# A change to a kernel

A Trainium2 kernel in Tile. Each change is traced through the code before it is run; then its result is given, and at the end why.

## The inputs

From the reference program:

~~~python
D_MODEL = 2048
BATCH = 1
SEQ = 512
DEPTH = 1
CHUNK = 64
D_MIX = D_MODEL
D_CONV = D_MIX // 2
CONV_GROUPS = 8
CONV_WIDTH = 3
D_GLA_V = D_MIX - D_CONV
GLA_HEADS = 4
GLA_DV = D_GLA_V // GLA_HEADS
GLA_DK = GLA_DV // 2
D_GLA_K = GLA_HEADS * GLA_DK
GATE_RANK = 16
GATE_NORMALIZER = 16.0
D_FF = 4 * D_MODEL
EPS = 1e-6
IN_SIZES = (D_CONV, D_CONV, D_CONV, D_GLA_K, D_GLA_K, D_GLA_V, D_GLA_V, GATE_RANK)
D_IN = sum(IN_SIZES)
kernel_name = "hymba_conv_gla_sqrelu_block"
_drawn_inputs = setup_inputs
def setup_inputs(seed: int = 0) -> dict:
    key = jax.random.key(seed)
    ks = jax.random.split(key, 14)
    f32 = jnp.float32
    nrm = lambda k, shape, s: jax.random.normal(k, shape, f32) * s
    gain = lambda k, shape: 1.0 + 0.02 * jax.random.normal(k, shape, f32)
    return {
        "x": jax.random.normal(ks[0], (BATCH, SEQ, D_MODEL), f32),
        "norm1_g": gain(ks[1], (DEPTH, D_MODEL)),
        "w_in": nrm(ks[2], (DEPTH, D_MODEL, D_IN), D_MODEL ** -0.5),
        "w_gate_up": nrm(ks[3], (DEPTH, GATE_RANK, D_GLA_K), GATE_RANK ** -0.5),
        "b_gate": nrm(ks[4], (DEPTH, D_GLA_K), 0.1),
        "conv_w": nrm(ks[5], (DEPTH, D_CONV, CONV_WIDTH), CONV_WIDTH ** -0.5),
        "conv_norm_g": gain(ks[6], (DEPTH, D_CONV)),
        "gla_norm_g": gain(ks[7], (DEPTH, GLA_DV)),
        "w_out": nrm(ks[8], (DEPTH, D_MIX, D_MODEL), D_MIX ** -0.5),
        "norm2_g": gain(ks[9], (DEPTH, D_MODEL)),
        "w_ff1": nrm(ks[10], (DEPTH, D_MODEL, D_FF), D_MODEL ** -0.5),
        "w_ff2": nrm(ks[11], (DEPTH, D_FF, D_MODEL), D_FF ** -0.5),
        "norm_f_g": gain(ks[12], (D_MODEL,)),
    }
def setup_inputs(seed=0):
    import zlib
    import numpy as np
    out = dict(_drawn_inputs(seed))
    spreads = {}
    factors = {'b_gate': 3.608,
     'conv_norm_g': 4.672,
     'gla_norm_g': 7.89,
     'norm2_g': 3.511,
     'norm_f_g': 2.913}
    for name, (base, spread) in spreads.items():
        noise = np.random.default_rng([zlib.crc32(name.encode()), seed]).standard_normal(out[name].shape)
        drawn = base * np.exp(spread * noise) if base else spread * noise
        out[name] = __import__('jax').numpy.asarray(drawn.astype(out[name].dtype))
    for name, factor in factors.items():
        out[name] = (out[name] * factor).astype(out[name].dtype)
    return out
~~~

## The kernel

This version passes the check below. Parts that the changes do not touch are left out, as marked.

~~~python
from contextlib import ExitStack, nullcontext
import concourse.bass as bass
import concourse.tile as tile
from concourse import mybir
from concourse.masks import make_identity
from concourse._compat import with_exitstack
F32 = mybir.dt.float32
F32R = mybir.dt.float32r
AF = mybir.ActivationFunctionType
ALU = mybir.AluOpType
PSUM = bass.MemoryType.PSUM
P = 128
SEQ = 512
D = 2048
NT = SEQ // P
KT = D // P
D_CONV = 1024
NG = 8
HEADS = 4
DK = 128
DV = 256
CHUNK = 64
NCHUNK = SEQ // CHUNK
RANK = 16
D_FF = 4 * D
EPS = 1e-6
UNIT = 1056
HALF = SEQ // 2
NPAIR = D_FF // (2 * P)
FORMS = (1, 5, 7, 3, 6, 2, 4)
RAWS = 4
ORDERS = ((1, 3, 2, 5, 7, 6, 4), (1, 6, 5, 3, 7, 2, 4))
NPRE = 2
Q0, K0, V0, O0, A0 = 3072, 3584, 4096, 5120, 6144
@with_exitstack
def hymba_kernel(
    ctx, tc, x, x_t, w_low, w_v, w_pairs, w_feat, w_gate, conv_w, conv_g, g1, g2, gla_g, gf,
    w_out, w_out_tail, w_ff1, w_ff2, w_ff2_short, w_ff2_last, out,
):
    nc = tc.nc
    V, S, T, G = nc.vector, nc.scalar, nc.tensor, nc.gpsimd
    const = ctx.enter_context(tc.tile_pool(name="const", bufs=1))
    act = ctx.enter_context(tc.tile_pool(name="act", bufs=1))
    wp = ctx.enter_context(tc.tile_pool(name="wp", bufs=2))
    front = ctx.enter_context(ExitStack())
    ps = front.enter_context(tc.tile_pool(name="ps", bufs=1, space=PSUM))
    def bank(name, tag="mm"):
        return ps.tile([P, 512], F32, name=name, tag=tag, bufs={"mm": 4, "aux": 2, "one": 2}[tag])
    def const_tile(name, shape, dt=F32):
        return const.tile(shape, dt, name=name, tag=name)
    last_cast = [None]
    def unit(src, n, name, pieces=1, before=None):
        raw = wp.tile([P, UNIT], F32, name=f"raw_{name}", tag="raw", bufs=RAWS)
        hi = wp.tile([P, UNIT], F32R, name=f"hi_{name}", tag="hi", bufs=3)
        lo = wp.tile([P, UNIT], F32R, name=f"lo_{name}", tag="lo", bufs=3)
        m = n // pieces
        for p in range(pieces):
# ... lines 58 to 64 left out
    def mm3(dst, l, r, start, stop):
        T.matmul(dst, l[0], r[0], start=start, stop=False)
        T.matmul(dst, l[0], r[1], start=False, stop=False)
        T.matmul(dst, l[1], r[0], start=False, stop=stop)
    def slot(name, i, shape):
        return act.tile(shape, F32R, name=name, tag=f"s{i}")
    pair_tiles = {}
    def parts(name, kt):
        if kt % 2 == 0 or (name, kt // 2) not in pair_tiles:
            pair_tiles[name, kt // 2] = [
                slot(f"{name}{p}_{kt // 2}", kt // 2 + 8 * n, [P, 2, SEQ]) for n, p in enumerate("hl")
            ]
        return [t[:, kt % 2, :] for t in pair_tiles[name, kt // 2]]
    def split_scaled(src, g, name, kt):
        hi, lo = parts(name, kt)
        S.activation(hi, src, AF.Copy, scale=g)
        V.scalar_tensor_tensor(out=lo, in0=src, scalar=g, in1=hi.bitcast(F32), op0=ALU.mult, op1=ALU.subtract)
        return hi, lo
    def split(src, name, kt, into=None):
        hi, lo = into or parts(name, kt)
        S.copy(hi, src)
        V.tensor_tensor(out=lo, in0=src, in1=hi.bitcast(F32), op=ALU.subtract)
        return hi, lo
    def rsqrt_of(dst, a, pool, name):
        t = pool.tile(list(a.shape), F32, name=f"t_{name}", tag=f"rs_t{a.shape[1]}", bufs=1)
        if a.shape[1] == SEQ:
            S.activation(dst, a, AF.Abs_reciprocal_sqrt)
            S.activation(t, dst, AF.Square)
            V.scalar_tensor_tensor(out=t, in0=t, scalar=-0.5, in1=a, op0=ALU.mult, op1=ALU.mult)
            V.scalar_tensor_tensor(out=dst, in0=t, scalar=1.5, in1=dst, op0=ALU.add, op1=ALU.mult)
            return
        S.activation(dst, a, AF.Sqrt)
        V.reciprocal(dst, dst)
        V.scalar_tensor_tensor(out=t, in0=dst, scalar=-0.5, in1=dst, op0=ALU.mult, op1=ALU.mult)
        V.tensor_tensor(out=t, in0=t, in1=a, op=ALU.mult)
        V.scalar_tensor_tensor(out=dst, in0=t, scalar=1.5, in1=dst, op0=ALU.add, op1=ALU.mult)
    def rsqrt_of_sum(dst, last, rest, n, pool, name):
        a, b, t = (pool.tile([P, 1], F32, name=f"{q}_{name}", tag=f"rl{q}") for q in "abt")
        V.tensor_reduce(out=a, in_=rest, op=ALU.add, axis=mybir.AxisListType.X)
        mean_eps(a, a, n)
        V.tensor_scalar_mul(b, a, -0.5)
        S.activation(dst, last, AF.Sqrt, bias=a, scale=1.0 / n)
        V.scalar_tensor_tensor(out=b, in0=last, scalar=-0.5 / n, in1=b, op0=ALU.mult, op1=ALU.add)
        V.reciprocal(dst, dst)
        V.scalar_tensor_tensor(out=t, in0=dst, scalar=b, in1=dst, op0=ALU.mult, op1=ALU.mult)
        V.scalar_tensor_tensor(out=dst, in0=t, scalar=1.5, in1=dst, op0=ALU.add, op1=ALU.mult)
    def sum_parts(dst, w, hl):
        T.matmul(dst, w, hl[0], start=True, stop=False)
        T.matmul(dst, w, hl[1], start=False, stop=True)
    def mean_eps(a, ss, n):
        V.tensor_scalar(out=a, in0=ss, scalar1=1.0 / n, scalar2=EPS, op0=ALU.mult, op1=ALU.add)
    g1t = const_tile("g1t", [P, KT])
    nc.scalar.dma_start(g1t, g1)
# ... lines 118 to 122 left out
    g2t = const_tile("g2t", [P, KT])
    cgt = const_tile("cgt", [P, NG])
    cwt = const_tile("cwt", [P, 3 * NG])
    for t, s in ((g2t, g2), (cgt, conv_g), (cwt, conv_w)):
        nc.gpsimd.dma_start(t, s)
    glag = const_tile("glag", [P, 2])
    nc.gpsimd.dma_start(glag, gla_g)
    S.mul(glag, glag, float(DK) ** -0.5)
    r1 = const_tile("r1", [P, NT])
# ... lines 132 to 138 left out
    G.affine_select(
        out=later, in_=later, pattern=[[-1, P]], compare_op=ALU.is_gt, fill=0.0,
        base=0, channel_multiplier=1,
    )
    V.memset(later[CHUNK:, :CHUNK], 0.0)
# ... lines 144 to 148 left out
    V.memset(block[CHUNK:, 1:2], 1.0 / 16.0)
    def feature_major(wsrc, src, name, hook=None):
        b = bank(f"fm_{name}")
        for kt in range(KT):
            if kt % 8 == 0:
                h, l = unit(wsrc[:, kt * P : (kt + 8) * P], 1024, f"{name}_{kt}")
            c = slice(kt % 8 * P, (kt % 8 + 1) * P)
            mm3(b, (h[:, c], l[:, c]), src[kt], kt == 0, kt == KT - 1)
            if hook:
                hook(kt)
        return b
    def token_major(src, wsrc, w0, nunit, ncol, ktu, name, put, hook=None, before=None, ready=(), ahead=None):
        bs = [bank(f"tm_{name}{i}") for i in range(NT)]
        last = nunit * ktu - 1
        for j in range(nunit):
# ... lines 164 to 167 left out
            for i in range(NT):
                t = slice(i * P, (i + 1) * P)
                for m in range(ktu):
                    kt = j * ktu + m
                    c = slice(m * ncol, (m + 1) * ncol)
                    mm3(bs[i][:, :ncol], (src[kt][0][:, t], src[kt][1][:, t]), (h[:, c], l[:, c]), kt == 0, kt == last)
            if hook:
                hook(j)
        if ahead:
            ahead()
# ... lines 178 to 180 left out
    def load_quarters(src, i0, n, name, order=(0, 1, 2, 3)):
        raws = [None] * 4
        for q in order:
            raw = wp.tile([P, UNIT], F32, name=f"raw_{name}{q}", tag="raw", bufs=RAWS)
            nc.sync.dma_start(raw[:, :n], src[i0 + q])
            raws[q] = raw[:, :n]
        return raws
    last_low = [None]
    def split_w(src, n, name, own=None, tag="own", bufs=1):
        if own is None:
            hi = wp.tile([P, UNIT], F32R, name=f"hi_{name}", tag="hi", bufs=3)
            lo = wp.tile([P, UNIT], F32R, name=f"lo_{name}", tag="lo", bufs=3)
        else:
            hi, lo = (
                own.tile([P, n], F32R, name=f"{e}_{name}", tag=tag if bufs > 1 else f"{tag}{e}", bufs=bufs)
                for e in ("hi", "lo")
            )
        S.copy(hi[:, :n], src)
        last_low[0] = V.tensor_tensor(out=lo[:, :n], in0=src, in1=hi[:, :n].bitcast(F32), op=ALU.subtract)
        return hi, lo
    def plus(in0, in1, n, name, into=None):
        w = into
        if w is None:
            w = sums[-1].tile([P, 1024], F32, name=f"w_{name}", tag="w", bufs=2)[:, :n]
        V.tensor_tensor(out=w, in0=in0, in1=in1, op=ALU.add)
        return w
    def block_forms(src, i0, n, name, order=(0, 1, 2, 3)):
        b12, b11, b21, b22 = load_quarters(src, i0, n, name, order)
        w = {}
        def parts_of(f, *own):
            if f in (5, 6) and 1 not in w:
                w[1] = plus(b11, b12, n, f"{name}5")
                w["early"] = f == 6
            if f == 6:
                w[3] = plus(w[1], b21, n, f"{name}6", None if w["early"] else w[1])
            if f == 4:
                w[4] = plus(w[3], b22, n, f"{name}4", w[3])
            if f == 7:
                w[7] = plus(b11, b21, n, f"{name}7")
            v = {1: b12, 3: b21, 2: b22, 5: w.get(1), 6: w.get(3), 4: w.get(4), 7: w.get(7)}[f]
            return split_w(v, n, f"{name}{f}", *own)
        return parts_of
    keep = front.enter_context(ExitStack())
    kp = keep.enter_context(tc.tile_pool(name="kp", bufs=1))
    kk = kp.tile([P, NT, 512], F32, name="kk", tag="kk")
    alow = kp.tile([P, NT, RANK], F32, name="alow", tag="alow")
    ss1 = kp.tile([P, NT, 2], F32, name="ss1", tag="ss1")
    a1 = kp.tile([P, NT], F32, name="a1", tag="a1")
    r1sq = kp.tile([P, NT], F32, name="r1sq", tag="r1sq")
    def along_free(dst, col, factor, name, pool):
        b = bank(f"{name}_ps", "one")
        d = None
        for i in range(NT + 1):
            if i:
                T.matmul(b[:, (i - 1) * P : i * P], onesg, d, start=True, stop=True)
            if i < NT:
                d = pool.tile([P, P], F32, name=f"{name}_d{i}", tag="diag", bufs=1)
                V.tensor_scalar_mul(d, ident, col[:, i : i + 1])
                yield
        S.activation(dst, b, AF.Copy, scale=factor)
    v_keep = [tc.dram_tile([P, NT, DV], F32, name=f"v_keep{h}") for h in range(HEADS)]
    og_keep = [tc.dram_tile([P, 2, SEQ], F32, name=f"og_keep{h}") for h in range(HEADS)]
    q_keep = [tc.dram_tile([P, 2, SEQ], F32, name=f"q_keep{h}") for h in range(HEADS // 2)]
    cb_keep = [tc.dram_tile([P, 2, SEQ], F32, name=f"cb_keep{h}") for h in range(NG // 2)]
    ch_keep = [[tc.dram_tile([P, 2, SEQ], F32, name=f"{n}_keep{h}") for h in range(NPRE // 2)] for n in ("cc", "ch")]
    u = []
    w_ready = []
    yt = [None] * KT
    banks_taken = [0]
    def next_bank(name):
        tag = ("mm", "mm", "mm", "mm", "aux", "aux", "one", "one")[banks_taken[0] % 8]
        banks_taken[0] += 1
        return bank(name, tag)
    with tc.tile_pool(name="mb", bufs=1) as mb:
        sums.append(mb)
        uforms = [{} for _ in range(KT // 2)]
        xp = [None] * (KT // 2)
        def x_pair(p):
            tag = ("b4", "b4", "w")[p % 3]
            xp[p] = mb.tile([P, 2, SEQ], F32, name=f"xt_{p}", tag=tag, bufs={"b4": 4, "w": 2}[tag])
            return xp[p]
        def load_u(p):
            part = x_pair(p)
            nc.sync.dma_start(part, x_t[:, 2 * p : 2 * p + 2, :])
            for m in range(2):
                S.activation(part[:, m, :], part[:, m, :], AF.Copy, scale=g1t[:, 2 * p + m : 2 * p + m + 1])
                u.append(parts("u", 2 * p + m))
            hi, lo = pair_tiles["u", p]
            S.copy(hi, part)
            V.tensor_tensor(out=lo, in0=part, in1=hi.bitcast(F32), op=ALU.subtract)
        def load_first(kt):
            part = (xp[kt // 2] if kt % 2 else x_pair(kt // 2))[:, kt % 2, :]
            nc.sync.dma_start(part, x_t[:, kt, :])
            u.append(split_scaled(part, g1t[:, kt : kt + 1], "u", kt))
        def u_forms(p):
            b = xp[p].rearrange("p a (b c) -> p (a b) c", b=2)
            t75, t63 = (
                mb.tile([P, 2, HALF], F32, name=f"uf{n}_{p}", tag=("q", "t", "x", "v")[p % 2 * 2 + n]) for n in range(2)
# ... lines 279 to 284 left out
            hi, lo = (mb.tile([P, 4, HALF], F32R, name=f"U{q}{p}", tag=f"U{q}{p}") for q in "hl")
# ... lines 286 to 325 left out
        def norm1():
            for i in range(NT):
                for c in range(2):
                    xi = mb.tile([P, D // 2], F32, name=f"x_{i}{c}", tag="b4", bufs=4)
                    nc.gpsimd.dma_start(xi, x[i * P : (i + 1) * P, c * (D // 2) : (c + 1) * (D // 2)])
                    S.activation(xi, xi, AF.Square, accum_out=ss1[:, i, c : c + 1])
                    yield
            V.tensor_reduce(out=a1, in_=ss1, op=ALU.add, axis=mybir.AxisListType.X)
            mean_eps(a1, a1, D)
            rsqrt_of(r1, a1, mb, "r1")
            V.tensor_tensor(out=r1sq, in0=r1, in1=r1, op=ALU.mult)
            yield from along_free(r1b, r1, float(P), "r1b", mb)
        steps1 = norm1()
        def project_v(n):
            dst = {}
            had = {}
            def value(f, name, in1, kind):
                t = mb.tile([P, 2, HALF], F32, name=f"{name}_{n}", tag=name)
                V.tensor_tensor(out=t, in0=dst[f].rearrange("p (a b) -> p a b", a=2), in1=in1, op=kind)
                had[name] = t
            def block(f, q, in1, kind):
                t = mb.tile([P, 2, HALF], F32, name=f"c{q}_{n}", tag="b4", bufs=4)
                V.tensor_tensor(out=t, in0=dst[f].rearrange("p (a b) -> p a b", a=2), in1=in1, op=kind)
                nc.gpsimd.dma_start(v_keep[2 * n + q % 2][:, q // 2 * 2 : q // 2 * 2 + 2, :], t)
            for grp in range(2):
                forms = block_forms(w_v, 4 * (2 * n + grp), 1024, f"v{n}{grp}", (0, 2, 3, 1) if grp == 0 else (0, 1, 2, 3))
                for f in ORDERS[grp]:
                    hi, lo = forms(f)
                    if f not in dst:
                        while len(dst) > 1 and later_copies:
                            later_copies.pop(0)()
# ... lines 357 to 371 left out
                    if f == 1:
                        had["q"] = mb.tile([P, 2, HALF], F32, name=f"q_{n}", tag="q")
# ... lines 374 to 389 left out
        for _ in steps1:
            pass
        def feature_pair(g, name):
            forms = block_forms(w_pairs, 4 * g, 1024, name)
            def product(f, dst, start):
                hi, lo = forms(f)
                for p in range(KT // 2):
                    c = slice(p * P, (p + 1) * P)
                    sh, sl = uforms[p][f]
                    for m, (l, r) in enumerate(((hi, sh), (hi, sl), (lo, sh))):
                        T.matmul(
                            dst[:, :HALF], l[:, c], r, start=start and p == m == 0,
                            stop=p == KT // 2 - 1 and m == 2, skip_group_check=True,
                        )
            def half(tag):
                return mb.tile([P, HALF], F32, name=f"{tag}_{name}", tag=tag)
            ba, bc, bd, bb, be = (next_bank(f"{k}_{name}") for k in "acdbe")
            y = mb.tile([P, 2, SEQ], F32, name=f"y_{name}", tag="b4", bufs=4)
            product(1, ba, True)
            q1 = half("q")
            S.copy(q1, ba[:, :HALF])
            product(5, bc, True)
            q5 = half("x")
            S.copy(q5, bc[:, :HALF])
            product(7, bd, True)
            product(3, bc, False)
            product(6, bb, True)
            u_ = half("t")
            V.tensor_tensor(out=u_, in0=bb[:, :HALF], in1=q1, op=ALU.subtract)
            v_ = half("v")
            V.tensor_tensor(out=v_, in0=bd[:, :HALF], in1=u_, op=ALU.add)
            V.tensor_tensor(out=y[:, 0, :HALF], in0=bc[:, :HALF], in1=u_, op=ALU.add)
            V.tensor_tensor(out=y[:, 0, HALF:], in0=q5, in1=v_, op=ALU.add)
            product(2, ba, False)
            product(4, be, True)
            S.copy(y[:, 1, :HALF], ba[:, :HALF])
            V.tensor_tensor(out=y[:, 1, HALF:], in0=be[:, :HALF], in1=v_, op=ALU.subtract)
            return y
        def times_r1(y):
            V.tensor_tensor(
                out=y, in0=y, in1=r1b.rearrange("p (a b) -> p a b", a=1).to_broadcast([P, 2, SEQ]), op=ALU.mult
            )
        for g in range(HEADS):
            y = feature_pair(g, f"og{g}")
            times_r1(y)
            S.activation(y, y, AF.Silu)
            nc.gpsimd.dma_start(og_keep[g], y)
        g0 = HEADS
        for n in range(2):
            for g in range(NPRE // 2):
                y = feature_pair(g0, f"c{'ch'[n]}{g}")
                times_r1(y)
                nc.gpsimd.dma_start(ch_keep[n][g], y)
                g0 += 1
        for keep_to in (*q_keep, *cb_keep):
            nc.gpsimd.dma_start(keep_to, feature_pair(g0, f"p{g0}"))
            g0 += 1
    with tc.tile_pool(name="mix", bufs=1, reuse_waits="tile") as mix:
        def wide(name, tag, bufs=1):
            return mix.tile([P, NT, 512], F32, name=name, tag=tag, bufs=bufs)
        r1sb = mix.tile([P, SEQ], F32, name="r1sb", tag="r1sb")
        eab = mix.tile([P, SEQ], F32, name="eab", tag="eab")
        temps = mix.tile([P, NT, 512], F32R, name="temps", tag="yr", bufs=2)
        graw = mix.tile([96, 512], F32, name="graw", tag="ha")
        g3 = temps[:96, 1, :]
        kd = [kk, wide("kk_odd", "kk2")]
        al3 = mix.tile([P, NT, 96], F32R, name="al3", tag="al3")
        alt = temps[:96, 2, :]
        dec_ps = bank("dec", "one")
        dec = mix.tile([P, HEADS * NCHUNK], F32, name="dec_s", tag="dec_s")
        def gate_alt():
            b = bank("altr", "aux")
            for i in range(NT):
                T.transpose(b[:96, i * P : (i + 1) * P], al3[:, i, :].bitcast(F32), ident)
            S.copy(alt, b[:96, :])
        mag = wide("mag", "og0")
        ls = wide("ls", "og1")
        def gate_in(i):
            b = bank(f"lg_{i}", "aux")
            T.matmul(b, alt[:, i * P : (i + 1) * P], g3, start=True, stop=True)
            S.activation(mag[:, i, :], b, AF.Abs)
            V.tensor_scalar_min(ls[:, i, :], b, 0.0)
        def gate_log():
            S.activation(mag, mag, AF.Exp, scale=-1.0)
            S.activation(mag, mag, AF.Ln, bias=1.0)
            V.tensor_tensor(out=ls, in0=ls, in1=mag, op=ALU.subtract)
        def gate_decay(i):
            hl = [mix.tile([P, 512], F32R, name=f"ls{p}_{i}", tag=f"{'hc'[i % 2]}{p}") for p in "hl"]
# ... lines 478 to 480 left out
            t = mix.tile([P, 512], F32, name=f"ge_{i}", tag="ha")
            S.activation(t, b, AF.Exp)
            for dst, c in ((kd[1], slice(CHUNK, P)), (kk, slice(0, CHUNK))):
                V.scalar_tensor_tensor(
                    out=dst[c, i, :], in0=kk[c, i, :], scalar=r1sq[c, i : i + 1], in1=t[c],
                    op0=ALU.mult, op1=ALU.mult,
                )
            G.memset(kk[CHUNK:, i, :], 0.0)
# ... lines 489 to 497 left out
        def load_head(h):
            queue = nc.gpsimd if h > 1 else nc.sync
            vv = mix.tile([P, NT, DV], F32, name=f"vv_{h}", tag="vv", bufs=3)
            queue.dma_start(vv, v_keep[h])
            qt = mix.tile([P, SEQ], F32, name=f"q_{h}", tag="q", bufs=3)
            queue.dma_start(qt, q_keep[h // 2][:, h % 2, :])
            vq[h] = vv, qt
        og = []
        def gate_setup():
            V.tensor_tensor(out=r1sb, in0=r1b, in1=r1b, op=ALU.mult)
            V.memset(graw, 0.0)
            for p in (0, 32, 64):
                nc.gpsimd.dma_start(graw[p : p + RANK + 1, :], w_gate)
            G.memset(kd[1][:CHUNK], 0.0)
            for i in range(NT):
# ... lines 513 to 521 left out
        def gates():
# ... lines 523 to 525 left out
            gate_alt()
            yield from along_free(eab, a1, float(P) * EPS, "eab", mix)
            V.tensor_copy(g3, graw)
            V.tensor_tensor(out=g3[32:64], in0=graw[32:64], in1=g3[32:64].bitcast(F32), op=ALU.subtract)
# ... lines 530 to 542 left out
            for h in range(HEADS):
                nc.gpsimd.dma_start(og[h // 2][:, h % 2 * 2 : h % 2 * 2 + 2, :], og_keep[h])
        def gla(h):
            states = []
# ... lines 547 to 550 left out
            def outputs(c):
                t = slice(c * CHUNK, (c + 1) * CHUNK)
                for d in range(2):
                    T.matmul(
                        o[d][:, t], states[c][:, d * P : (d + 1) * P], qt[:, t], start=True, stop=True,
                        skip_group_check=True,
                    )
            for c in range(NCHUNK):
# ... lines 559 to 564 left out
                st = mix.tile([P, DV], F32, name=f"st_{c}{h}", tag="st", bufs=4)
                if c == 0:
                    V.tensor_copy(st, kv[:, :DV])
                else:
                    V.scalar_tensor_tensor(
                        out=st, in0=states[-1], scalar=dec[:, h * NCHUNK + c : h * NCHUNK + c + 1],
                        in1=kv[:, :DV], op0=ALU.mult, op1=ALU.add,
                    )
                states.append(st)
# ... lines 574 to 577 left out
            sq = [mix.tile([P, SEQ], F32, name=f"osq_{h}{d}", tag=f"hs{d}") for d in range(2)]
# ... lines 579 to 581 left out
            hl = [mix.tile([P, SEQ], F32R, name=f"os{p}_{h}", tag=f"h{p}") for p in "hl"]
            split(sq[0], None, None, hl)
            yield from (None,) * 8
            m = bank(f"om_{h}", "one")
            sum_parts(m, onesr, hl)
            a = mix.tile([P, SEQ], F32, name=f"oa_{h}", tag="ha")
            V.scalar_tensor_tensor(out=a, in0=m, scalar=0.5 / DK, in1=eab, op0=ALU.mult, op1=ALU.add)
            rs = mix.tile([P, SEQ], F32, name=f"ors_{h}", tag="hs1")
            rsqrt_of(rs, a, mix, f"o{h}")
            for d in range(2):
                k = 2 * h + d
                g = og[k // 4][:, k % 4, :]
                t = mix.tile([P, SEQ], F32, name=f"oy_{k}", tag="hs0")
                V.scalar_tensor_tensor(
                    out=t, in0=o[d], scalar=glag[:, d : d + 1], in1=rs, op0=ALU.mult, op1=ALU.mult
                )
                V.tensor_tensor(out=g, in0=t, in1=g, op=ALU.mult)
            yield
        yraw = []
        cc_taken = [None]
        def conv(j, hook, hook_last, before_last):
            if j % 4 == 0:
                yraw.append(wide(f"y_{j}", "yr", bufs=2))
            def tiles():
                cb = mix.tile([P, SEQ], F32, name=f"cb_{j}", tag="cb", bufs=2)
                nc.gpsimd.dma_start(cb, cb_keep[j // 2][:, j % 2, :])
                return cb, mix.tile([P, SEQ], F32, name=f"cc_{j}", tag=f"hs{j}" if j < NPRE else "cc")
            def up_tile():
                if 0 < j < NPRE:
                    up = wide(f"up_{j}", "og0").rearrange("p a b -> p (a b)")[:, : SEQ + 2]
                else:
                    up = mix.tile([P, SEQ + 2], F32, name=f"up_{j}", tag="up")
                V.memset(up[:, 0:2], 0.0)
                return up
            if j < NPRE:
                (cb, cc), up = tiles(), up_tile()
                nc.gpsimd.dma_start(cc, ch_keep[0][j // 2][:, j % 2, :])
                nc.gpsimd.dma_start(up[:, 2:], ch_keep[1][j // 2][:, j % 2, :])
                yield from (None,) * (11 if j else 50)
                b = up[:, 2:]
            else:
                n = 2 * (j - NPRE)
                b = feature_major(w_feat[n], u, f"cc{j}", hook)
                cb, cc = tiles()
                cc_taken[0] = V.tensor_tensor(out=cc, in0=b, in1=r1sb, op=ALU.mult)
                before_last()
                b = feature_major(w_feat[n + 1], u, f"ch{j}", hook_last)
                up = up_tile()
            with tc.issue_after(cc_taken[0].ins) if j < NPRE else nullcontext():
                V.tensor_tensor(out=up[:, 2:], in0=b, in1=cc, op=ALU.mult)
            yield
            cv = mix.tile([P, SEQ], F32, name=f"cv_{j}", tag="cv")
            w = lambda k: cwt[:, 3 * j + k : 3 * j + k + 1]
            S.activation(cv, up[:, 0:SEQ], AF.Copy, scale=w(0))
            for k in (1, 2):
                V.scalar_tensor_tensor(
                    out=cv, in0=up[:, k : k + SEQ], scalar=w(k), in1=cv, op0=ALU.mult, op1=ALU.add
                )
                yield
            V.tensor_tensor(out=cv, in0=cb, in1=cv, op=ALU.mult)
            sq = mix.tile([P, SEQ], F32, name=f"csq_{j}", tag=f"hs{j}" if j < NPRE else "cc")
            S.activation(sq, cv, AF.Square)
            hl = [mix.tile([P, SEQ], F32R, name=f"cs{p}_{j}", tag=f"c{p}") for p in "hl"]
            yield
            split(sq, None, None, hl)
            yield from (None,) * 8
            m = bank(f"cm_{j}", "one")
            sum_parts(m, onesr, hl)
            a = mix.tile([P, SEQ], F32, name=f"ca_{j}", tag="ca")
            V.tensor_tensor(out=a, in0=m, in1=eab, op=ALU.add)
            rs = mix.tile([P, SEQ], F32, name=f"crs_{j}", tag="ha" if j < NPRE else "up")
            rsqrt_of(rs, a, mix, f"c{j}")
            V.scalar_tensor_tensor(
                out=yraw[j // 4][:, j % 4, :], in0=cv, scalar=cgt[:, j : j + 1], in1=rs,
                op0=ALU.mult, op1=ALU.mult,
            )
            yield
        def y_conv(j):
            yt[8 + j] = split(yraw[j // 4][:, j % 4, :], "y", 8 + j)
        def y_last(kt):
            if kt < 8:
                yt[kt] = split(og[kt // 4][:, kt % 4, :], "y", kt)
            elif kt < 15:
                y_conv(kt - 8)
            if kt in (5, 9):
                w_ready.append(unit(w_out[len(w_ready)], 1024, f"ready{kt}"))
        def first_convs():
            gens = [conv(j, None, None, None) for j in range(NPRE)]
            for n in range(90):
                next(gens[0], None)
                if n >= 55:
                    next(gens[1], None)
                yield
        ahead = first_convs()
        def all_steps():
            for _ in gates():
                next(ahead, None)
                yield
            yield from ahead
            for h in range(HEADS):
                yield from gla(h)
                yield from (None,) * 6
        steps = all_steps()
        rest = [iter(())]
        calls = [0]
        def hook(kt):
            calls[0] += 1
            next(steps, None)
            if calls[0] % 2:
                next(steps, None)
            next(ahead, None)
            next(rest[0], None)
        def flush():
            for g in (steps, rest[0]):
                for _ in g:
                    pass
        for j in range(NPRE, NG):
            last = j == NG - 1
            g = conv(j, hook, y_last if last else hook, flush if last else lambda: None)
            next(g)
            rest[0] = g
        for _ in rest[0]:
            pass
        y_conv(NG - 1)
    keep.close()
    a_keep = [tc.dram_tile([7, P, 4, HALF], F32, name=f"a_keep{q}") for q in range(8)]
    a_parts = {q: [tc.dram_tile([4, P, 4, HALF], F32R, name=f"a_{e}{q}") for e in "hl"] for q in range(0, 8, 2)}
    a_last = tc.dram_tile([2, P, 4, HALF], F32, name="a_last")
    c_keep = [[tc.dram_tile([P, 2, HALF], F32, name=f"c_keep{n}{q}") for q in range(4)] for n in range(4)]
    sums.append(ctx.enter_context(tc.tile_pool(name="wt", bufs=1, reuse_waits="tile")))
    hf = ctx.enter_context(tc.tile_pool(name="hf", bufs=1))
    late = ExitStack()
    res = late.enter_context(tc.tile_pool(name="res", bufs=1))
# ... lines 715 to 718 left out
    def load_xs(n):
        for i in range(NT):
            if n < 4:
                xs[n][i] = res.tile([P, 512], F32, name=f"xr_{n}{i}", tag=f"x{n % 2}{i}")
            else:
                xs[n][i] = xs[3][i][:, HALF:]
            if n < 3:
                nc.gpsimd.dma_start(xs[n][i], x[i * P : (i + 1) * P, chunks[n]])
            elif n == 3:
                nc.gpsimd.dma_start(xs[n][i], x[i * P : (i + 1) * P, 1536:2048])
    for n in range(2):
        load_xs(n)
# ... lines 731 to 734 left out
    PLACES = {7: 0, 5: 1, 1: 2, 6: 4, 2: 5, 4: 6, 3: 7}
    h_tiles, summed = {}, set()
    def h_load(p, pool):
        h = h_tiles[p] = pool.tile([P, 8, HALF], F32, name=f"h_{p}", tag="h", bufs=2)
        for e, k0 in ((0, 2), (1, 5)):
# ... lines 740 to 747 left out
            else:
                V.scalar_tensor_tensor(
                    out=to, in0=b, scalar=g2t[:, kt : kt + 1], in1=r1b, op0=ALU.mult, op1=ALU.mult
                )
    def h_sums(p, pool, between=None):
        if p not in h_tiles:
            h_load(p, pool)
        h = h_tiles[p]
        summed.add(p)
        V.tensor_tensor(
            out=h[:, 0:2, :], in0=h[:, 3:4, :].to_broadcast([P, 2, HALF]), in1=h[:, 2:7:4, :], op=ALU.subtract
        )
        if between:
            between()
        V.tensor_tensor(out=h[:, 4, :], in0=h[:, 2, :], in1=h[:, 1, :], op=ALU.subtract)
        V.tensor_tensor(out=h[:, 7, :], in0=h[:, 5, :], in1=h[:, 4, :], op=ALU.subtract)
    def h_pair(p, pool):
        if p not in summed:
            h_sums(p, pool, (lambda: h_parts(p, 0)) if p >= 4 else None)
        elif p >= 4:
            h_parts(p, 0)
        h = h_tiles[p]
        if p < 4:
            if p == 0:
                for n, f in enumerate(FORMS):
                    wide_forms[f] = [
                        hf.tile([P, 4, HALF], F32R, name=f"S{q}{f}", tag=f"h{2 * n + m}") for m, q in enumerate("hl")
# ... lines 775 to 781 left out
    def h_parts(p, e):
        h = h_tiles[p]
        a, b = ((0, 3), (4, 8))[e]
        hi, lo = (
            act.tile([P, 4, HALF], F32R, name=f"S{q}{p}{e}", tag=f"s{2 * (p - 4) + e + 8 * m}")
# ... lines 787 to 796 left out
    with tc.tile_pool(name="n2", bufs=1) as n2:
        ready = {}
        def first_weights():
            forms = block_forms(w_ff1, 0, 1024, "f1_0")
            for f in (1, 5):
                ready[f] = forms(f)
            ready["forms"] = forms
        def out_chunk(n, wsrc, w0, nunit, ncol, ktu, hook, ready=(), ahead=None):
            def put(i, b):
                xc = xs[n][i][:, :ncol]
                last_added[0] = V.tensor_tensor(out=xc, in0=b[:, :ncol], in1=xc, op=ALU.add)
                sq = bank(f"sq2_{n}{i}", "one")
                S.activation(sq[:, :ncol], xc, AF.Square, accum_out=ss2[:, i, n : n + 1])
                for c in range(chunks[n].start, chunks[n].stop, HALF):
                    keep_x = c_keep[c % 1024 // HALF][i // 2 * 2 + c // 1024]
                    nc.gpsimd.dma_start(keep_x[:, i % 2, :], xc[:, c - chunks[n].start :][:, :HALF])
            token_major(yt, wsrc, w0, nunit, ncol, ktu, f"op{n}", put, hook, None, ready, ahead)
        def steps_of(n, at):
            def hook(j):
                if j == 1 and n:
                    with tc.issue_after(last_cast[0].ins):
                        for i in range(NT):
                            xc = xs[n - 1][i][:, : chunks[n - 1].stop - chunks[n - 1].start]
                            S.activation(xc, xc, AF.Copy, scale=r1[:, i : i + 1])
                for what, p in at.get(j, ()):
                    what(p, n2)
            return hook
        for n in range(3):
            at = {2: ((h_pair, 2 * n - 2),), 5: ((h_pair, 2 * n - 1),)} if n else {}
# ... lines 826 to 828 left out
        for n in (3, 4):
# ... lines 830 to 834 left out
            out_chunk(n, w_out_tail, 4 * (n - 3), 4, HALF, 4, steps_of(n, at), (), first_weights if n == 4 else None)
        def multiply(f, dst, start, pairs=range(8)):
            hi, lo = ready[f]
            if 7 in pairs:
                del ready[f]
            for p in pairs:
                c = slice(p * P, (p + 1) * P)
                sh, sl = hforms[p][f]
                for m, (l, r) in enumerate(((hi, sh), (hi, sl), (lo, sh))):
                    T.matmul(
                        dst[:, :HALF], l[:, c], r, start=start and p == m == 0,
                        stop=p == 7 and m == 2, skip_group_check=True,
                    )
# ... lines 848 to 855 left out
    def fbank(name):
        return fb.tile([P, 512], F32, name=name, tag="fb", bufs=8)
    stage = ctx.enter_context(tc.tile_pool(name="stage", bufs=1, reuse_waits="tile"))
    PLACE = {1: 0, 2: 1, 4: 2, 7: 3, 5: 4, 6: 5, 3: 6}
    first = [(hf, f"h{n}") for n in range(14)]
    second = [(act, f"s{k + 8 * m}") for e in range(2) for k in range(e, 8, 2) for m in range(2)]
    def in_slot(slot, name, dt=F32R):
        return slot[0].tile([P, 4, HALF], dt, name=name, tag=slot[1])
    aforms = {}
    raw_forms = {}
    def form_load(blk, grp, k):
        f = ORDERS[grp][k]
        if grp == 0 and PLACE[f] > 2:
            aforms[blk, 0, f] = [in_slot(first[2 * k + e], f"a{'hl'[e]}{blk}0{f}") for e in range(2)]
            for dst, src in zip(aforms[blk, 0, f], a_parts[2 * blk]):
                nc.gpsimd.dma_start(dst, src[PLACE[f] - 3])
            return
        m = 2 if (blk, grp) == (3, 1) else 4
        name = f"st_{blk}{grp}{f}"
        raw = stage.tile([P, 4, HALF], F32, name=name, tag="st", bufs=4)
        nc.gpsimd.dma_start(raw[:, :m, :], a_keep[2 * blk + grp][PLACE[f]][:, :m, :])
        raw_forms[blk, grp, k] = raw
    def form_split(blk, grp, k):
        f = ORDERS[grp][k]
        raw = raw_forms[blk, grp, k]
# ... lines 881 to 888 left out
        V.tensor_tensor(out=lo[:, :m, :], in0=raw[:, :m, :], in1=hi[:, :m, :].bitcast(F32), op=ALU.subtract)
        aforms[blk, grp, f] = hi, lo
    AGENDA_FIRST = (
# ... lines 892 to 894 left out
    AGENDA = (
# ... lines 896 to 904 left out
        for p, _, what, g, k in sorted(todo, key=lambda t: t[:2]):
            agenda.setdefault((8 * blk - 2 + p // 7, p % 7), []).append((what, blk, g, k))
    def on_agenda(*key):
        for what, *args in agenda.get(key, ()):
            what(*args)
    with tc.tile_pool(name="f1", bufs=1, reuse_waits="tile") as f1:
        sixth = [None]
        def second_norm():
            a2 = f1.tile([P, NT], F32, name="a2", tag="a2")
            V.tensor_reduce(out=a2, in_=ss2, op=ALU.add, axis=mybir.AxisListType.X)
            mean_eps(a2, a2, D)
            rsqrt_of(r2, a2, f1, "r2")
            V.reciprocal(a2, r1)
            V.tensor_tensor(out=r2, in0=r2, in1=a2, op=ALU.mult)
            V.tensor_tensor(out=r2, in0=r2, in1=r2, op=ALU.mult)
        for g in range(NPAIR):
            if g == 1:
                front.close()
                fb = ctx.enter_context(tc.tile_pool(name="fb", bufs=1, space=PSUM, reuse_waits="tile"))
            forms = block_forms(w_ff1, 4 * g, 1024, f"f1_{g}") if g else ready["forms"]
            def product(f, dst, start, pairs=range(8)):
                if f not in ready:
                    with tc.issue_after(sixth[0].ins) if g == 1 else nullcontext():
                        ready[f] = forms(f, *((stage, "st", 4) if (g, f) == (0, 6) else ()))
                    if (g, f) == (0, 6):
                        sixth[0] = last_low[0]
                        with tc.issue_after(sixth[0].ins):
                            second_norm()
                multiply(f, dst, start, pairs)
                if 7 in pairs:
                    on_agenda(g - NPAIR, FORMS.index(f))
            def half(name, bufs=2):
                return f1.tile([P, HALF], F32, name=f"{name}_{g}", tag=name, bufs=bufs)
# ... lines 938 to 942 left out
            y = f1.tile([P, 8, HALF], F32, name=f"y_{g}", tag="y", bufs=2)
# ... lines 944 to 965 left out
            if g >= NPAIR - 2:
                nc.gpsimd.dma_start(a_last[g - NPAIR + 2], y[:, 0:4, :])
                continue
            V.tensor_tensor(
# ... lines 970 to 972 left out
            V.tensor_tensor(out=y[:, 7, :], in0=y[:, 2, :], in1=y[:, 6, :], op=ALU.subtract)
            if g // 4 not in a_parts:
                nc.gpsimd.dma_start(
                    a_keep[g // 4][:, :, g % 4, :].rearrange("f p c -> p f c"), y[:, 1:8, :]
                )
                continue
            hi = stage.tile([P, 4, HALF], F32R, name=f"yh_{g}", tag="st", bufs=4)
            S.copy(hi, y[:, 4:8, :])
            lo = y[:, 4:8, :].bitcast(F32R)
            V.tensor_tensor(out=lo, in0=y[:, 4:8, :], in1=hi.bitcast(F32), op=ALU.subtract)
            nc.gpsimd.dma_start(a_keep[g // 4][:3, :, g % 4, :].rearrange("f p c -> p f c"), y[:, 1:4, :])
            for dst, src in zip(a_parts[g // 4], (hi, lo)):
                nc.gpsimd.dma_start(dst[:, :, g % 4, :].rearrange("f p c -> p f c"), src)
    with tc.tile_pool(name="ff", bufs=1, reuse_waits="tile") as ff:
        def product2(blk, grp, f, m, dst, hi, lo):
            ah, al = aforms[blk, grp, f]
            for k in range(m):
                c = slice(k * HALF, (k + 1) * HALF)
                for i in range(2):
                    t = slice(i * P, (i + 1) * P)
                    d = dst[:, i * HALF : (i + 1) * HALF]
                    for e, (l, r) in enumerate(((ah, hi), (ah, lo), (al, hi))):
                        T.matmul(
                            d, l[:, k, t], r[:, c], start=grp == k == i == e == 0,
                            stop=grp == 1 and k == m - 1 and e == 2, skip_group_check=True,
                        )
        def evict(blk, n, f, dst, had):
            p = dst[f].rearrange("p (a b) -> p a b", a=2)
            def value(name, in0, in1, kind, bufs):
                t = ff.tile([P, 2, HALF], F32, name=f"{name}_{blk}{n}", tag=name[0], bufs=bufs)
                V.tensor_tensor(out=t, in0=in0, in1=in1, op=kind)
                return t
            def block(q, in0, in1, kind):
                t = value(f"c{q}", in0, in1, kind, 4)
                for i in range(2):
                    k = q // 2 * 2 + i
                    S.activation(t[:, i, :], t[:, i, :], AF.Copy, scale=r2[:, k : k + 1])
                nc.gpsimd.dma_start(c_keep[n][q], t, accum_op=ALU.add)
            if f == 1:
                had["q"] = ff.tile([P, 2, HALF], F32, name=f"q_{blk}{n}", tag="q", bufs=1)
# ... lines 1013 to 1027 left out
        def load_x(n):
            for i in range(NT):
                for c in range(2):
                    nc.gpsimd.dma_start(x3t[i][c][:, n, :], c_keep[n][i // 2 * 2 + c][:, i % 2, :])
        order = (0, 2, 1, 3)
        units_of = [(n, j) for n in order for j in range(2)]
        early = {}
        def ask_early():
            for g in range(2):
                early["a", g] = ff.tile([P, 4, HALF], F32, name=f"raw_a{g}", tag=f"early{g}")
                nc.sync.dma_start(early["a", g], a_last[g])
            for n, j in units_of[:4]:
                early[n, j] = stage.tile([P, 4, HALF], F32, name=f"raw_e{n}{j}", tag="st", bufs=4)
                nc.sync.dma_start(early[n, j].rearrange("p a b -> p (a b)"), w_ff2_last[2 * n + j])
        due = []
        def evict_one():
            evict(*due.pop(0))
        for blk in range(4):
            for n in range(4):
# ... lines 1047 to 1049 left out
                for grp in range(2):
# ... lines 1051 to 1057 left out
                    for f in ORDERS[1 if carried else grp]:
                        with tc.issue_after(last_low[0].ins) if blk == n == grp == 0 else nullcontext():
                            hi, lo = forms(f)
                        if f not in dst:
                            dst[f] = fbank(f"f2_{blk}{n}{f}")
                        product2(blk, grp, f, m, dst[f], hi, lo)
                        if grp == 1:
                            due.append((blk, n, f, dst, had))
                        if due and (grp == 0 or len(due) > waiting):
                            evict_one()
                        on_agenda(8 * blk + 2 * n + grp, ORDERS[grp].index(f))
                    while due and grp == 1 and (blk < 3 or n == 3):
                        evict_one()
# ... lines 1071 to 1079 left out
        slots = first + second[:7]
        taken = [0]
        def next_slot(name):
            taken[0] += 1
            return in_slot(slots[taken[0] - 1], name)
        def pair_split(src, name):
            hi, lo = next_slot(f"{name}h"), next_slot(f"{name}l")
            last_cast[0] = S.copy(hi, src)
            V.tensor_tensor(out=lo, in0=src, in1=hi.bitcast(F32), op=ALU.subtract)
            return hi, lo
        w2 = {}
        def last_weights(n, j):
            if (n, j) in early:
                raw = early[n, j]
            else:
                raw = wp.tile([P, UNIT], F32, name=f"raw_e{n}{j}", tag="raw", bufs=RAWS)[:, :1024]
                nc.sync.dma_start(raw, w_ff2_last[2 * n + j])
                raw = raw.rearrange("p (a b) -> p a b", a=4)
            hi, lo = pair_split(raw, f"w{n}{j}")
            for e in range(2):
                w2[n, 2 * j + e] = [t[:, 2 * e : 2 * e + 2, :].rearrange("p a b -> p (a b)") for t in (hi, lo)]
# ... lines 1101 to 1108 left out
        gft = [stage.tile([P, 4, HALF], F32, name=f"gft{c}", tag="st", bufs=4) for c in range(2)]
        for c in range(2):
            nc.gpsimd.dma_start(
                gft[c], gf[:, c * 1024 : (c + 1) * 1024].to_broadcast([P, 1024]).rearrange("p (a b) -> p a b", a=4)
            )
        ss3 = ff.tile([P, NT, 5], F32, name="ss3", tag="ss3")
        V.memset(ss3, 0.0)
        def flat(t, n):
            return t[n // 2][:, 2 * (n % 2) : 2 * (n % 2) + 2, :].rearrange("p a b -> p (a b)")
        for i in range(NT):
# ... lines 1119 to 1121 left out
            for n in order:
                b = fbank(f"e_{i}{n}")
                halves = [slice(0, HALF), slice(HALF, 512)] if (i, n) == (NT - 1, 3) else [slice(0, 512)]
                for h, c in enumerate(halves):
# ... lines 1126 to 1128 left out
                    V.scalar_tensor_tensor(
                        out=x3[n][:, c], in0=b[:, c], scalar=r2[:, i : i + 1], in1=x3[n][:, c], op0=ALU.mult, op1=ALU.add
                    )
                    sq = ff.tile([P, 2, HALF], F32, name=f"sq3_{n}{i}{h}", tag="c", bufs=4)
# ... lines 1133 to 1137 left out
                    if n < 3:
                        V.tensor_tensor(out=x3[n], in0=x3[n], in1=flat(gft, n), op=ALU.mult)
                    else:
                        if h == 0:
                            x3g = ff.tile([P, 2, HALF], F32, name=f"x3g_{i}", tag="x", bufs=1)
                            x3g = x3g.rearrange("p a b -> p (a b)")
                        V.tensor_tensor(out=x3g[:, c], in0=x3[n][:, c], in1=flat(gft, n)[:, c], op=ALU.mult)
            a3 = ff.tile([P, 1], F32, name=f"a3_{i}", tag="a3", bufs=2)
            r3 = ff.tile([P, 1], F32, name=f"r3_{i}", tag="r3", bufs=2)
            if i == NT - 1:
                rsqrt_of_sum(r3, ss3[:, i, 4:5], ss3[:, i, 0:4], D, ff, f"f{i}")
            else:
                V.tensor_reduce(out=a3, in_=ss3[:, i, :], op=ALU.add, axis=mybir.AxisListType.X)
                mean_eps(a3, a3, D)
                rsqrt_of(r3, a3, ff, f"f{i}")
            cs = [slice(n * 512, (n + 1) * 512) for n in range(4)]
            for n in range(2):
                S.activation(x3[n], x3[n], AF.Copy, scale=r3)
            V.tensor_scalar_mul(x3[2], x3[2], r3)
            V.tensor_scalar_mul(x3[3], x3g, r3)
            for n in (2, 0, 3, 1):
                queue = nc.scalar if i == NT - 1 and n == 1 else nc.sync
                queue.dma_start(out[t, cs[n]], x3[n])
def laid_out(inputs):
    import numpy as np
    get = lambda n: np.ascontiguousarray(inputs[n])
    def units(w, ktu, ncol):
        k, n = w.shape
        w = w.reshape(k // (P * ktu), ktu, P, n // ncol, ncol).transpose(3, 0, 2, 1, 4)
        return np.ascontiguousarray(w).reshape(-1, P, ktu * ncol)
    w = get("w_in")[0]
    t0 = np.concatenate([w[:, A0:], w[:, K0:V0]], axis=1)
    feat = []
    for j in range(NPRE, NG):
        for base in (D_CONV, 2 * D_CONV):
            feat.append(w[:, base + j * P : base + (j + 1) * P])
    pairs = [w[:, O0:A0], *(w[:, c : c + NPRE * P] for c in (D_CONV, 2 * D_CONV)), w[:, Q0:K0], w[:, : NG * P]]
    wo = np.concatenate([get("w_out")[0][1024:], get("w_out")[0][:1024]])
    ff2 = get("w_ff2")[0]
    def quarters(w, m):
        w = w.reshape(m, 2, P, 2, 4, HALF).transpose(4, 1, 3, 2, 0, 5).reshape(4, 4, P, m * HALF)
        return w[:, [1, 0, 2, 3]]
    f2 = np.stack([quarters(ff2[1024 * q : 1024 * (q + 1)], 4) for q in range(7)])
    f2_full = np.concatenate([f2[:6].reshape(3, 2, 4, 4, P, 1024).transpose(0, 2, 1, 3, 4, 5).reshape(-1, P, 1024),
                              f2[6].reshape(-1, P, 1024)])
    def feature_pairs(w):
        n = w.shape[1] // (2 * P)
        w = w.reshape(8, 2, P, n, 2, P).transpose(3, 1, 4, 2, 0, 5).reshape(n, 4, P, 8 * P)
        return np.ascontiguousarray(w[:, [1, 0, 2, 3]]).reshape(4 * n, P, 8 * P)
    wv = w[:, V0:O0].reshape(2, 4, 2, P, 2, 2, HALF).transpose(4, 0, 2, 5, 3, 1, 6).reshape(4, 4, P, 4 * HALF)
    return {
        "x": get("x")[0],
        "x_t": get("x")[0].T.reshape(KT, P, SEQ).transpose(1, 0, 2),
        "w_low": units(t0, 4, 264),
        "w_v": np.ascontiguousarray(wv[:, [1, 0, 2, 3]]).reshape(-1, P, 4 * HALF),
        "w_pairs": feature_pairs(np.concatenate(pairs, axis=1)),
        "w_feat": units(np.concatenate(feat, axis=1), 16, 128),
        "w_gate": np.concatenate([get("w_gate_up")[0], get("b_gate")], axis=0),
        "conv_w": get("conv_w")[0].reshape(NG, P, 3).transpose(1, 0, 2).reshape(P, 3 * NG),
        "conv_g": get("conv_norm_g")[0].reshape(NG, P).T,
        "g1": get("norm1_g")[0].reshape(KT, P).T,
        "g2": get("norm2_g")[0].reshape(KT, P).T,
# ... lines 1200 to 1208 left out
def build(nc, shapes):
    args = [nc.dram_tensor(f"in_{n}", s, F32, kind="ExternalInput").ap() for n, s in shapes.items()]
    args.append(nc.dram_tensor("out_0", (SEQ, D), F32, kind="ExternalOutput").ap())
    with tile.TileContext(nc) as tc:
        hymba_kernel(tc, *args)
def kernel(**inputs):
    import numpy as np
    import concourse.bacc as bacc
    from concourse.bass_utils import run_bass_kernel_spmd
    arrays = {n: np.ascontiguousarray(a) for n, a in laid_out(inputs).items()}
    nc = bacc.Bacc("TRN2", target_bir_lowering=False, num_devices=1, dynamic_dma_scratch_size=8192)
    build(nc, {n: a.shape for n, a in arrays.items()})
    r = run_bass_kernel_spmd(nc, [{f"in_{n}": a for n, a in arrays.items()}], core_ids=[0])
    return r.results[0]["out_0"][None]
~~~

## The check

Each version is built for the chip and then run in the instruction-level simulator with its race detector on. The run must end, and the outputs must be finite and agree with the reference within bounds. A version can fail by a data race, a semaphore race, a deadlock, NaN or inf, wrong values, a read of memory that it has not written, or a refusal by the build. The simulator fills memory that was never written with NaN and refuses most reads of bytes that still belong to an earlier tile. Tile gives a tile its slot at its first write; tiles of one tag take their slots in the order in which the code first writes them, while other ready work may be reordered; a deadlock over slots is found when the kernel is built.

## Change 1, to the kernel above

~~~diff
--- before.py
+++ after.py
@@ -31,6 +31,7 @@
 RAWS = 4
 ORDERS = ((1, 3, 2, 5, 7, 6, 4), (1, 6, 5, 3, 7, 2, 4))
 NPRE = 2
+SECOND = (4, 5)
 Q0, K0, V0, O0, A0 = 3072, 3584, 4096, 5120, 6144
 @with_exitstack
 def hymba_kernel(
@@ -242,6 +243,7 @@
     og_keep = [tc.dram_tile([P, 2, SEQ], F32, name=f"og_keep{h}") for h in range(HEADS)]
     q_keep = [tc.dram_tile([P, 2, SEQ], F32, name=f"q_keep{h}") for h in range(HEADS // 2)]
     cb_keep = [tc.dram_tile([P, 2, SEQ], F32, name=f"cb_keep{h}") for h in range(NG // 2)]
+    cc_second = tc.dram_tile([P, 2, SEQ], F32, name="cc_second")
     ch_keep = [[tc.dram_tile([P, 2, SEQ], F32, name=f"{n}_keep{h}") for h in range(NPRE // 2)] for n in ("cc", "ch")]
     u = []
     w_ready = []
@@ -441,6 +443,11 @@
                 times_r1(y)
                 nc.gpsimd.dma_start(ch_keep[n][g], y)
                 g0 += 1
+        y = feature_pair(g0, "cc2")
+        for _ in range(2):
+            times_r1(y)
+        nc.gpsimd.dma_start(cc_second, y)
+        g0 += 1
         for keep_to in (*q_keep, *cb_keep):
             nc.gpsimd.dma_start(keep_to, feature_pair(g0, f"p{g0}"))
             g0 += 1
@@ -620,12 +627,17 @@
                 yield from (None,) * (11 if j else 50)
                 b = up[:, 2:]
             else:
-                n = 2 * (j - NPRE)
-                b = feature_major(w_feat[n], u, f"cc{j}", hook)
-                cb, cc = tiles()
-                cc_taken[0] = V.tensor_tensor(out=cc, in0=b, in1=r1sb, op=ALU.mult)
+                n = 2 * (j - NPRE) - sum(i < j for i in SECOND)
+                if j not in SECOND:
+                    b = feature_major(w_feat[n], u, f"cc{j}", hook)
+                    cb, cc = tiles()
+                    cc_taken[0] = V.tensor_tensor(out=cc, in0=b, in1=r1sb, op=ALU.mult)
+                    n += 1
+                else:
+                    cb, cc = tiles()
+                    nc.gpsimd.dma_start(cc, cc_second[:, SECOND.index(j), :])
                 before_last()
-                b = feature_major(w_feat[n + 1], u, f"ch{j}", hook_last)
+                b = feature_major(w_feat[n], u, f"ch{j}", hook_last)
                 up = up_tile()
             with tc.issue_after(cc_taken[0].ins) if j < NPRE else nullcontext():
                 V.tensor_tensor(out=up[:, 2:], in0=b, in1=cc, op=ALU.mult)
@@ -687,7 +699,7 @@
         def hook(kt):
             calls[0] += 1
             next(steps, None)
-            if calls[0] % 2:
+            if calls[0] % 3:
                 next(steps, None)
             next(ahead, None)
             next(rest[0], None)
@@ -1169,9 +1181,10 @@
     t0 = np.concatenate([w[:, A0:], w[:, K0:V0]], axis=1)
     feat = []
     for j in range(NPRE, NG):
-        for base in (D_CONV, 2 * D_CONV):
+        for base in (D_CONV, 2 * D_CONV)[j in SECOND :]:
             feat.append(w[:, base + j * P : base + (j + 1) * P])
-    pairs = [w[:, O0:A0], *(w[:, c : c + NPRE * P] for c in (D_CONV, 2 * D_CONV)), w[:, Q0:K0], w[:, : NG * P]]
+    pairs = [w[:, O0:A0], *(w[:, c : c + NPRE * P] for c in (D_CONV, 2 * D_CONV)),
+             w[:, D_CONV + SECOND[0] * P : D_CONV + (SECOND[1] + 1) * P], w[:, Q0:K0], w[:, : NG * P]]
     wo = np.concatenate([get("w_out")[0][1024:], get("w_out")[0][:1024]])
     ff2 = get("w_ff2")[0]
     def quarters(w, m):
~~~

### Trace

1. The diff, hunk by hunk.
- `SECOND = (4, 5)`: a new constant.
- `cc_second`: a new DRAM tile [128, 2, 512].
- In `mb`: one more `feature_pair(g0, "cc2")`, two `times_r1`, a DMA to `cc_second`. It touches five PSUM banks, tags `b4`, `q`, `x`, `t`, `v`, `raw`, `hi`, `lo`, `w`, and `g0`.
- `conv`: a new index `n` into `w_feat`; for j = 4, 5 tile `cc` (tag "cc") is filled by DMA and one `feature_major` goes.
- `hook`: the second `next(steps)` runs on 2 of 3 calls instead of 1 of 2.
- `laid_out`: `feat` loses two blocks, `pairs` gains 256 columns.

2. Does `g0` match `pairs`? Each pair is 256 columns. og takes pairs 0 to 3, cc takes 4, ch takes 5, the new block takes 6, q takes 7 and 8, cb takes 9 to 12. In the kernel `g0` starts at 4, is 6 after the `ch_keep` loop, "cc2" uses 6, and `g0 += 1` starts q at 7. The last pair reads quarters 48 to 51 of 52. The new columns run from 1024 + 512 = 1536 to 1024 + 768 = 1792, the cc features of groups 4 and 5. `y[:, 0]` is group 4, and `SECOND.index(j)` gives 0 for j = 4 and 1 for j = 5.

3. Does `n` match `feat`? `(D_CONV, 2 * D_CONV)[True:]` keeps only ch. The list is 0 cc2, 1 ch2, 2 cc3, 3 ch3, 4 ch4, 5 ch5, 6 cc6, 7 ch6, 8 cc7, 9 ch7.
- j = 2: n = 0, then 1. j = 3: n = 2, then 3.
- j = 4: n = 4 − 0 = 4. j = 5: n = 6 − 1 = 5.
- j = 6: n = 8 − 2 = 6, then 7. j = 7: n = 10 − 2 = 8, then 9.
`units(..., 16, 128)` yields ten entries, so index 9 is the last valid one.

4. Scale. The old line multiplies cc by `r1sb`, which is `r1b * r1b`, and leaves ch unscaled. Two `times_r1(y)` give `r1b` squared, in place in SBUF on VectorE; only rounding differs. `r1b` is written by `steps1`, drained before `feature_pair` is defined.

5. Who writes `cc_second` before its read? `nc.gpsimd.dma_start(cc_second, y)` covers the whole tile, in `mb`. The read comes in `mix`, on a tracked `tc.dram_tile`, so Tile orders it. Both sides are fp32 and `cc` is in SBUF, which a DMA may write.

6. PSUM rotation. `next_bank` advances five more. Any five consecutive entries of the eight-long list hold at most 4 "mm", 2 "aux", 2 "one", the slot counts. All five banks are read out inside the call, so no offset leaves one short. `y` is read by its DMA and frees its `b4` slot. No pool grows.

7. Tag "cc" has one slot: can the DMA's first write come before the last reader of the earlier tile is even traced? Order on the tag is cc_j, csq_j, cc_{j+1}. Before the change cc_{j+1} was written after 16 hook calls, each with `next(rest[0], None)`. For j = 4, `tiles()` and the DMA now come at once, while the rest of conv(3) has not advanced: conv(3) stands at the `yield` after `up[:, 2:] = b * cc`. Thus cc_3 has had its last reader, and the order of first writes becomes cc_3, cc_4, csq_3.

8. Follow cc_4 and csq_3. cc_4 takes the slot once cc_3 is released. Its only reader is `V.tensor_tensor(out=up[:, 2:], in0=b, in1=cc, op=ALU.mult)` in conv(4), traced after `feature_major(..., "ch4", hook)`. During those hooks the rest of conv(3) is traced: call 1 one tap, call 2 one tap, call 3 `cv = cb * cv` and `S.activation(sq, cv, AF.Square)` into csq_3, tag "cc". csq_3 needs the single slot, which cc_4 holds until the multiply into up_4 finishes.

9. Can that multiply run without csq_3? It writes up_4, from `up_tile()`, tag "up", one slot, first written by `V.memset(up[:, 0:2], 0.0)`. The same tag serves `rs = mix.tile(..., tag="ha" if j < NPRE else "up")`. Counting the rest of conv(3): calls 1 to 3 as above, call 4 `split(sq, ...)` and the first of eight yields, calls 5 to 11 the other seven, call 12 `sum_parts`, `a`, `rsqrt_of(rs, ...)` and the write to `yraw`. Twelve is under sixteen, so crs_3 is first written in the code before up_4. Order on "up": up_3, crs_3, up_4.

10. The cycle.
- up_4 comes after crs_3 on tag "up" and needs its release.
- crs_3 is written from `a`, `a` from `m`, `m` from `hl`, `hl` from csq_3.
- csq_3 comes after cc_4 on tag "cc" and needs its release.
- cc_4 is released only after the multiply that writes up_4.
Reordering ready work cannot break it: first writes within a tag keep code order, so csq_3 cannot pass cc_4 and up_4 cannot pass crs_3. Is `bufs` really one? The `cc_{j}`, `csq_{j}`, `up_{j}` and `crs_{j}` tiles give no `bufs`, and the pool is opened with `bufs=1`. In the old code csq_3 and crs_3 were both traced during the hooks of "cc4", before cc_4 was written, which is what kept the chain open. `before_last()` is `lambda: None` for j = 4, so nothing flushes the rest. The same cycle repeats at j = 5 with cc_5, csq_4, crs_4, up_5.

11. Tag "cb", two slots. cb_4 is loaded while cb_3 is unread: two live tiles. cb_5 is loaded after the rest of conv(3) has read cb_3 at call 3, so this tag fits.

12. Hook counts. Calls before `flush` fall from 11 × 16 = 176 to 9 × 16 = 144. Advances of `steps` go from 176 × 1.5 = 264 to 144 × 5/3 = 240, and `flush` drains any remainder at j = 7. Each rest needs 12 calls and gets at least 16 before `rest[0] = g` replaces it, so none is dropped. `cc_taken[0]` is set after 16 calls, while conv(0) first yields 50 times and `ahead` advances at most 3 per call, at most 48. The interleaving with `gates` and `gla` depends on lines left out.

13. Weighing. Indices, scale, banks and the DRAM round trip hold. The slot cycle of step 10 rests on printed lines and holds on every schedule. A deadlock over slots is found at build time, before any run, so the version is expected to fail there as a deadlock.

Verdict before the run: it deadlocks (chance of passing: 4 in 100).

### Result

The version deadlocked.

~~~text
DeadlockException: Deadlock detected!
Tile yh_4_5982 (needed by I-5984, InstTensorCopy from kernel.py::86) is waiting for a slot of tag 's4' of pool 'act' (bufs=1); all of that tag's slots are held by uh_4_428.
Tile yh_5_6000 (needed by I-6002, InstTensorCopy from kernel.py::86) is waiting for a slot of tag 's5' of pool 'act' (bufs=1); all of that tag's slots are held by uh_5_436.
Tile csq_3_5266 (needed by I-5267, InstActivation from kernel.py::655) is waiting for a slot of tag 'cc' of pool 'mix' (bufs=1); all of that tag's slots are held by cc_4_5243.
Tile cb_6_5634 (needed by I-5635, InstDMACopy from kernel.py::614) is waiting for a slot of tag 'cb' of pool 'mix' (bufs=2); all of that tag's slots are held by cb_4_5241, cb_5_5377.
Tile yh_0_5922 (needed by I-5924, InstTensorCopy from kernel.py::86) is waiting for a slot of tag 's0' of pool 'act' (bufs=1); all of that tag's slots are held by uh_0_145.
Tile fm_cc7_5748 (needed by I-5755, InstMatmult from kernel.py::67) is waiting for a slot of tag 'mm' of pool 'ps' (bufs=4); all of that tag's slots are held by fm_cc6_5503, fm_ch4_5245, fm_ch5_5381, fm_ch6_5638.
Tile hi_ready5_5956 (needed by I-5959, InstTensorCopy from kernel.py::63) is waiting for a slot of tag 'hi' of pool 'wp' (bufs=3); all of that tag's slots are held by hi_cc7_0_5750, hi_cc7_8_5815, hi_ch7_0_5914.
Tile raw_op0_3_6206 (needed by I-6209, InstDMACopy from kernel.py::62) is waiting for a slot of tag 'raw' of pool 'wp' (bufs=4); all of that tag's slots are held by raw_ch7_8_5973, raw_op0_2_6176, raw_ready5_5955, raw_ready9_5991.
If the tiles on a line above must be live at the same time, raise bufs= for their tag or give some of them another tag.
  line 1233, in kernel: build(nc, {n: a.shape for n, a in arrays.items()})
  line 1225, in build: with tile.TileContext(nc) as tc:
~~~

## Trying a fix

Step 10 found it: `csq_3` waits for tag 'cc' (bufs=1) of pool 'mix', held by `cc_4`; `cb_6` waits behind `cb_4` and `cb_5`. A repair must write `cc_4` and `cc_5` after the preceding convolution's remainder; loading after "ch" needs no extra slot.

~~~diff
--- before.py
+++ after.py
@@ -634,9 +634,9 @@
                     cc_taken[0] = V.tensor_tensor(out=cc, in0=b, in1=r1sb, op=ALU.mult)
                     n += 1
-                else:
+                before_last()
+                b = feature_major(w_feat[n], u, f"ch{j}", hook_last)
+                if j in SECOND:
                     cb, cc = tiles()
                     nc.gpsimd.dma_start(cc, cc_second[:, SECOND.index(j), :])
-                before_last()
-                b = feature_major(w_feat[n], u, f"ch{j}", hook_last)
                 up = up_tile()
             with tc.issue_after(cc_taken[0].ins) if j < NPRE else nullcontext():
~~~

The sixteen hooks of "ch4" now trace the twelve remaining steps of `conv(3)` before the load, so tag "cc" runs cc_3, csq_3, cc_4 and tag "up" runs up_3, crs_3, up_4. The same holds for j = 5. No tile is added. The PSUM bank of "ch4" stays held until its load lands, but three other "mm" slots remain. The left-out gate and `gla` lines under the new hook rate are the remaining risk, a small one. Chance of passing: 89 in 100.

The patched version passed the check.

The run confirms that loading `cc_4` and `cc_5` after the "ch" hooks lets the build order every tile and keeps the outputs within bounds; the patched version was not run on a chip. The patch cures the fault for the check. It gives up tracing the `cc_second` and `cb` loads ahead of the "ch" matmuls. Both groups share the patched branch, and no run tested either alone. The "must" of the try is too strong: a second slot for tag "cc", or another tag for the two loaded tiles, would also break the cycle of step 10. Neither was run, and the printed lines do not show whether the pool has room for it.

## Why change 1 failed

The rule that decides the case is the one stated under The check: tiles of one tag take their slots in the order in which the code first writes them, while other ready work may be reordered. A one-slot tag therefore deadlocks when the tile in the slot can be released only through work that depends on a later tile of that tag.

On a chip. The build stops while the instructions are being ordered, so no program exists and nothing reaches a chip.

The trace in hindsight. Steps 7 to 10 decided it. One detail of step 8 is false: call 1 traces two taps, the `S.activation` with `w(0)` and the k = 1 step, not one; the call numbers are unaffected. The patched version keeps the `w_feat` indices, the double `times_r1` and `calls[0] % 3`, and its pass bears out steps 2 to 6 for the simulator. It also shows that the interleaving with the left-out `gates` and `gla` lines, which step 12 left open, is accepted in the patched order. The repeat at j = 5 from step 10 is not named in the message; it rests on the code. The wait of cb_6 is one that step 11 did not reach, and it likely follows from the stall.

To carry over. When a change moves a tile's first write, or removes work that was traced ahead of it, list the first writes of each affected tag in code order, including those of any generator still pending. Check that no tile's release depends, directly or through other tags, on a tile that has to wait for that tile's slot.
